# A change to a kernel

A Trainium2 kernel in raw Bass. Each change is traced through the code before it is run; then its result is given, and at the end why.

## The inputs

From the reference program:

~~~python
D_MODEL = 1024
BATCH = 1
SEQ = 1024
DEPTH = 2
CTX_LEN = 256
GRID_W = 64
D_BRANCH = D_MODEL // 2
N_EVEN = (DEPTH + 1) // 2
N_ODD = DEPTH // 2
POOL_WINDOWS = (2, 4, 8, 16)
POOL_GROUP = D_BRANCH // len(POOL_WINDOWS)
SHORT_CONV_W = 3
RWKV_HEAD = 64
RWKV_HEADS = D_BRANCH // RWKV_HEAD
D_DECAY_LORA = 32
D_AAA_LORA = 32
D_GATE_LORA = 96
CONF_CONV_W = 31
EVEN_IN = 6 * D_BRANCH
ODD_IN = 8 * D_BRANCH
NORM_EPS = 1e-6
LNX_EPS = 64e-5
CONF_LN_EPS = 1e-5
_first_inputs = first_inputs
_narrow_inputs = first_inputs
DEPTH_2 = 1
N_ATT_HEADS = 8
ATT_HEAD_DIM = 64
ATT_WIDTH = N_ATT_HEADS * ATT_HEAD_DIM
KV_LATENT = 128
IDX_HEADS = 4
IDX_DIM = 64
TOPK_MAX = 256
Q_BLOCK = 128
N_MLP_GROUPS = 8
MLP_GROUP_DIM = 64
MLP_WIDTH = N_MLP_GROUPS * MLP_GROUP_DIM
CHUNK = 128
MIX_WIDTH = ATT_WIDTH + MLP_WIDTH
D_FF = 2816
DEEPNORM_ALPHA = float((2 * DEPTH_2) ** 0.25)
DEEPNORM_BETA = float((8 * DEPTH_2) ** -0.25)
LN_EPS = 1e-5
_first_inputs_2 = second_inputs
def setup_inputs(seed=0):
    out = dict(first_inputs(seed))
    for name, value in second_inputs(seed + 1).items():
        if name != "x":
            out[name + "_2"] = value
    return out
def setup_inputs(seed=0):
    import zlib
    import numpy as np
    out = dict(_drawn_inputs(seed))
    spreads = {}
    factors = {'kv_norm_g_2': 2.745}
    for name, (base, spread) in spreads.items():
        noise = np.random.default_rng([zlib.crc32(name.encode()), seed]).standard_normal(out[name].shape)
        drawn = base * np.exp(spread * noise) if base else spread * noise
        out[name] = __import__('jax').numpy.asarray(drawn.astype(out[name].dtype))
    for name, factor in factors.items():
        out[name] = (out[name] * factor).astype(out[name].dtype)
    return out
~~~

## The kernel

This version passes the check below. Parts that the changes do not touch are left out, as marked.

~~~python
from contextlib import ExitStack, contextmanager
import itertools
import concourse.bass as bass
import numpy as np
from concourse import mybir
P = 128
D = 1024
KD = D // P
SEQ = 1024
CTX = 256
T = SEQ + CTX
DB = 512
JB = DB // P
LINE = 64
PAD_T = SEQ + 2 + CTX
# ... lines 16 to 22 left out
MAIN_CHUNKS = [(0, 512), (512, 512)]
ALL_CHUNKS = MAIN_CHUNKS + [(SEQ, CTX)]
PAD_CHUNKS = [(0, 512), (512, 512), (1024, PAD_T - 1024)]
POOL_WINDOWS = (2, 4, 8, 16)
N_LEVELS = 6
HALF = 64
# ... lines 29 to 42 left out
        self.base = 0
# ... lines 44 to 63 left out
def program(nc, A):
# ... lines 65 to 69 left out
    dram = lambda name, shape: nc.dram_tensor(name, shape, fp32)
    y_out = dram("y_out", [KD, P, T])
    gate_in = dram("gate_in", [JB, P, SEQ])
    u_pad = dram("u_pad", [JB, P, PAD_T + 2])
    scan_in = dram("scan_in", [8, JB, P, PAD_T])
    gate_o = dram("gate_o", [JB, P, SEQ])
    bonus_o = dram("bonus_o", [JB, P, SEQ])
# ... lines 77 to 79 left out
    S_R, S_K, S_V, S_KK, S_LD0, S_A0, S_LD1, S_A1 = range(8)
    with root:
        def sb(ctx, name, shape):
            return ctx.enter_context(nc.sbuf_tensor(name, shape, fp32))
        def sem(name):
            return Sem(nc, root, name)
        def two_views(ctx, name, shape, dtypes=(fp32, fp32r)):
            at = -(-nc.sbuf_base // 32) * 32
            first = ctx.enter_context(nc.sbuf_tensor(name, shape, dtypes[0]))
            return first, nc.alloc_sbuf_tensor_at(name + "_again", shape, dtypes[1], offset=at)
        PS = root.enter_context(nc.psum_tensor("PS", [P, 8 * 512], fp32))
        def bank(b, n=512, at=0):
            return PS[:, b * 512 + at:b * 512 + at + n]
        xT = sb(root, "xT", [P, KD, T])
# ... lines 94 to 99 stand in the diff
            return vec[:, VCOL[name] + j:VCOL[name] + j + n]
        dve_step, act_step, pool_step = sem("dve_step"), sem("act_step"), sem("pool_step")
        loaded = sem("loaded")
# ... lines 103 to 106 left out
        stored = [sem(f"stored{s}") for s in range(2)]
# ... lines 108 to 111 left out
        landed = [sem(f"landed{s}") for s in range(4)]
        slot_in = [sem(f"slot_in{s}") for s in range(2)]
        slot_free = [sem(f"slot_free{s}") for s in range(2)]
# ... lines 115 to 143 left out
            def square(self, act, gi, n):
                t, w = self.span(gi)
                i = gi * KD + n
                if i >= 2:
                    used, at = divmod(i - 2, KD)
                    if at == KD - 1:
                        act.wait_ge(totalled.h, totalled.base + sum(len(q) for q in self.groups[:used + 1]))
                    else:
                        act.wait_ge(summed.h, summed.base + used * (KD - 1) + at + 1)
                nc.scalar.activation(self.tile(gi, n), xT[:, n, t:t + w], ACT.Square).then_inc(squared.h, 1)
# ... lines 154 to 181 left out
        sq_done, sum_done, std_done, norm_done, mean_done, cen_done = [
            sem(n) for n in ("sq_done", "sum_done", "std_done", "norm_done", "mean_done", "cen_done")]
        def eps_col(e):
            return epsc[:, EPS[e]:EPS[e] + 1]
        class Parts:
            def __init__(self, ctx, name, kt, width):
                self.high = ctx.enter_context(nc.sbuf_tensor(f"{name}_high", [P, kt, width], fp32r))
                self.low = ctx.enter_context(nc.sbuf_tensor(f"{name}_low", [P, kt, width], fp32r))
# ... lines 190 to 193 left out
        class Weights:
            def __init__(self, ctx, name, kt):
                self.raw, self.raw_rest = two_views(ctx, f"{name}_raw", [P, 2, kt, P])
                self.high = ctx.enter_context(nc.sbuf_tensor(f"{name}_wh", [P, 2, kt, P], fp32r))
# ... lines 198 to 483 left out
        def combine_stage(name, ring, w_dram, rhs, chunks, groups, update, squares, norm, primed, following, cut=Cut):
# ... lines 485 to 570 left out
        def deepnorm_update(m, t, w, at, alpha=ALPHA):
            x = xT[:, m, t:t + w]
            return nc.vector.scalar_tensor_tensor(x, x, alpha, PS[:, at:at + w], ALU.mult, ALU.add)
        def in_e_stage(ring, parts, head, following):
# ... lines 575 to 599 left out
            with ExitStack() as ctx:
# ... lines 601 to 612 left out
                with nc.Block("in_e") as block:
# ... lines 614 to 710 left out
                    def _(dve):
# ... lines 712 to 796 left out
                        shift, scale, gate = mods["o"][1], mods["o"][0], mods["o"][2]
# ... lines 798 to 800 left out
                        link(nc.vector.scalar_tensor_tensor(scale[:, :, :], scale[:, :, :], 1.0, both("norm_o", 0), ALU.add,
                                                            ALU.mult))
# ... lines 803 to 817 left out
            ya_stored.base += 16 * JB
# ... lines 819 to 837 stand in the diff
                low1_g = sb(ctx, "low1_g", [P, JB, 96])
                low2 = sb(ctx, "low2", [P, DB])
                low2_g = sb(ctx, "low2_g", [96, DB])
                heads_in = sb(ctx, "heads_in", [P, JB, COPIES])
# ... lines 842 to 930 stand in the diff
                            if j >= 3:
                                act.wait_ge(M["kk_summed"], j - 2)
                            nc.scalar.activation(sq[:, j % 3, :], zk[:, j, :], ACT.Square, scale=v("k_k", j))\
                                .then_inc(M["kk_squared"], 1)
                        def pair(i):
                            j, n, c = pairs[i]
                            t, w = PAD_CHUNKS[c]
                            act.wait_ge(M["pair_done"], 2 * i + 2)
                            if j >= 2 and c == 0:
                                act.wait_ge(lo_stored[j % 2 * 2 + n], 32 * (j // 2))
                                act.wait_ge(bon_made.h, bon_made.base + j - 1)
# ... lines 942 to 974 stand in the diff
                        nc.vector.tensor_scalar(bonus_at[:, :], v("k_a", 0, 4), -2.0, 2.0, ALU.mult, ALU.add)\
                            .then_inc(M["bonus_placed"], 1)
                        for j in range(JB):
# ... lines 978 to 984 stand in the diff
                                mu = (3 + n) * 4 + j
                                o = um[:, n, j, :]
# ... lines 987 to 1030 stand in the diff
                        def low_rank(j):
                            pe.wait_ge(M["mixed"], 3 * j + 3)
                            for c, (t, w) in enumerate(PAD_CHUNKS):
                                for n in range(2):
                                    lo = HALF * n
                                    last = nc.tensor.matmul(PS[lo:lo + HALF, t:t + w], low1[:, j, lo:lo + HALF],
                                                            um[:, n, j, t:t + w], start=j == 0, stop=j == JB - 1,
                                                            skip_group_check=True)
# ... lines 1039 to 1054 stand in the diff
                            j, n, c = pairs[i]
                            t, w = PAD_CHUNKS[c]
                            if i >= 2:
                                pe.wait_ge(M["pair_ready"], 2 * i - 2)
                            for d in range(2):
                                at = 64 * n + 32 * d
# ... lines 1061 to 1125 stand in the diff
            MASKED = 6
            PRODUCTS = 16
# ... lines 1128 to 1138 left out
            with ExitStack() as ctx:
                tin = sb(ctx, "scan_tin", [P, 12, JB, P])
                AR = sb(ctx, "AR", [P, 2, 2, JB, NC, 2, HALF])
# ... lines 1142 to 1160 left out
                ST = sb(ctx, "ST", [P, 2, JB, HALF])
# ... lines 1162 to 1185 left out
                with nc.Block("scan") as block:
                    @block.sync
                    def _(sp):
# ... lines 1189 to 1195 left out
                        def load_turn(fwd, bwd, transposed=None, products=None):
                            for d, (lo, at, t) in enumerate(((4, S_LD0, fwd), (10, S_LD1, bwd))):
                                load_first(lo, at, 1, t, ld_in[d])
                            for n, (lo, count, at, d) in enumerate(PIECES):
# ... lines 1200 to 1203 left out
                                load_first(lo, at, count, (fwd, bwd)[d], scan_in_sem)
# ... lines 1205 to 1207 left out
                        sp.dma_start(masks[:, :, :], A["masks"]).then_inc(loaded.h, 16)
# ... lines 1209 to 1211 left out
                        load_first(9, S_KK, 1, bwd, akk_in)
                        load_first(0, S_R, 3, fwd, rkv_in)
# ... lines 1214 to 1219 stand in the diff
                            load_turn(n * P, SEQ - P - n * P, 8 * turn + 2, turn * PRODUCTS)
                    @block.vector
                    def _(dve):
                        link = Link(dve, dve_step)
                        r, k_, vv, kk, ld, aa = range(6)
# ... lines 1225 to 1376 left out
                    def _(act):
# ... lines 1378 to 1388 left out
                        def copy_turned(g, p, lo, hi):
                            for n in range(lo, hi):
                                act.wait_ge(S["transposed"], g * 8 + (n + 1))
                                nc.scalar.activation(tok[:, p, n // 2, n % 2].rearrange("p j k -> p (j k)"), bank(6 + n % 2),
                                                     ACT.Copy).then_inc(S["tok_ready"], 1)
                        def identities():
                            act.wait_ge(loaded.h, loaded.base + 16)
                            act.wait_ge(pool_step.h, pool_step.base + 2)
                            eye = masks[:, M_EYE].unsqueeze(1).to_broadcast([P, NC * 2 * JB, HALF])
                            for x in (LMB[:, :, :, 0:HALF].rearrange("p c u t -> p (c u) t"),
# ... lines 1399 to 1405 stand in the diff
                            if d == 0:
                                identities()
                        copy_turned(0, 0, 0, 8)
                        def body(g, p, out):
                            last = g == LAST
                            exps = [iter(()) if last else exponentials(g + 1, 1 - p, d) for d in range(2)]
                            def move(dst, src, done, n, ready):
                                act.wait_ge(S[done], n)
                                nc.scalar.activation(dst, src, ACT.Copy).then_inc(S[ready], 1)
# ... lines 1415 to 1514 left out
                            def spread(place, src, lhsT, rhs_, done):
                                for j, h, d in units:
                                    u, at = unit_at(j, h), halves[src(h, d)]
                                    b, n, to = place(h, d)
                                    ins = nc.tensor.matmul(bank(b, HALF, (n + j) * HALF)[halves[to]], lhsT[at, u],
                                                           rhs_[at, u], start=True, stop=True)
                                    if j == JB - 1:
                                        ins.then_inc(S[done], 1)
# ... lines 1523 to 1645 left out
        def rwkv_out_stage(yT, ring, following):
# ... lines 1647 to 1652 left out
            with ExitStack() as ctx:
# ... lines 1654 to 1662 left out
                with nc.Block("rwkv_out") as block:
# ... lines 1664 to 1687 left out
                        def squares_summed(j):
                            pe.wait_ge(rows_kept.h, rows_kept.base + 2 * j + 2)
                            for c, (t, w) in enumerate(MAIN_CHUNKS):
                                last = nc.tensor.matmul(bank(4 + c)[0:NH], heads_in[:, j, :], sq[:, j % 2, t:t + w],
                                                        start=j == 0, stop=j == JB - 1, skip_group_check=True)
                            last.then_inc(heads_summed.h, 1)
# ... lines 1694 to 1733 left out
                    def _(act):
                        for j in range(JB):
# ... lines 1736 to 1740 left out
                            nc.scalar.activation(o[:, j], rows, ACT.Copy, scale=v("lnx_g", j)).then_inc(rows_kept.h, 1)
# ... lines 1742 to 1744 left out
                        for c, (t, w) in enumerate(MAIN_CHUNKS):
                            nc.scalar.activation(rstd[:, t:t + w], bank(4 + c)[0:NH], ACT.Sqrt, scale=1.0 / 64,
                                                 bias=eps_col(64e-5)[0:NH]).then_inc(std_done.h, 1)
                        act.wait_ge(loaded.h, loaded.base + 16)
# ... lines 1749 to 1761 left out
        def in_o_order():
            P1_AT, P2_AT, ZC_AT, ZD_AT = 20, 24, 16, 28
            tiles = [(at + j, kind, j) for j in range(JB) for at, kind in ((P2_AT, "gate"), (P1_AT, "conv"))]
# ... lines 1765 to 1771 stand in the diff
            tiles = in_o_order()
            n_tiles = len(tiles)
            MEAN_AFTER, VAR_AFTER = 24, 26
            MEAN_BANKS, VAR_BANKS = (6, 7), (2, 5)
            kept = {"shift", "plain", "silu", "out"}
            SHIFTED = {1: (S_K, MU_K), 2: (S_V, MU_V), 3: (S_R, MU_R)}
            rested, mixed = gated
# ... lines 1779 to 1782 left out
            def stores_ahead(m):
                return sum(tiles[q][1] in kept for q in range(m % 2, m, 2))
            h = head.t_buf[:, 0].rearrange("p k t -> p (k t)").rearrange("p (j t) -> p j t", j=JB)
            cv = head.t_buf[:, 1].rearrange("p k t -> p (k t)").rearrange("p (j t) -> p j t", j=JB)
            with ExitStack() as ctx:
# ... lines 1788 to 1791 left out
                def shifts_ahead(m):
                    return sum(t[1] == "shift" for t in tiles[:m])
                def psum(m):
                    return PS[:, m % 2 * 1536:m % 2 * 1536 + span(m)]
                with nc.Block("in_o") as block:
                    @block.sync
# ... lines 1798 to 1803 stand in the diff
                        nc.gpsimd.memset(zpad[:, :, SEQ + 1:SEQ + 3], 0.0)
                        nc.gpsimd.memset(zpad[:, :, PAD_T + 1:PAD_T + 2], 0.0).then_inc(pool_step.h, 1)
                    @block.tensor
                    def _(pe):
                        def product(m, c):
# ... lines 1809 to 1814 left out
                            def ready(k):
                                pe.wait_ge(parts_ready.h, parts_ready.base + head.count(c, k))
# ... lines 1817 to 2070 left out
                def rest(q, w):
                    return rests[allocation(q, w) % N_SLOTS]
# ... lines 2073 to 2424 left out
                        def gate(q, c, x, up, ready):
                            dve.wait_ge(silu_done.h, silu_done.base + gate_count(q, c))
                            dve.wait_ge(combined.h, combined_at(q, ready))
                            nc.vector.scalar_tensor_tensor(x, x, 0.5, up, ALU.mult, ALU.mult).then_inc(multiplied.h, 1)
# ... lines 2429 to 2672 left out
                        return {"gate": mT[:, tile % 8 % 4 + 4, :], "value": vz[:, tile % 4, :], "latent": cT[:, :],
                                "query": mT[:, tile % 4, :]}[kind]
# ... lines 2675 to 3334 left out
        ring = Weights(early, "ring_a", KD)
        with ExitStack() as ctx:
            norm_e = Norm(sb(ctx, "norm_e_std", [P, 3, 512]), "norm_e", ALL_CHUNKS, 1e-6, False, *mod_cols("e"), False, 0)
            setup_stage(ring, norm_e, [A["in_e"][0], A["in_e"][1]])
            parts = Parts(ctx, "in_e", KD, T)
            norm_e.place(ctx, parts)
            in_e_stage(ring, parts, norm_e, A["out_e"])
        with ExitStack() as seam:
            norm_o = Norm(sb(seam, "norm_o_std", [P, 3, 512]), "norm_o", ALL_CHUNKS, 1e-6, False, *mod_cols("o"), False, 1)
            with ExitStack() as even:
                yT = sb(even, "yT_e", [P, KD, T])
                combine_stage("out_e", ring, A["out_e"], yT, ALL_CHUNKS, [(0,), (1, 2)], gated_update(mods["e"][2]), True, norm_o,
# ... lines 3347 to 3355 stand in the diff
            ring = Weights(seam, "ring_b", KD)
            final_norm = Norm(std, "final_norm", MAIN_CHUNKS, 1e-6, False, lambda k, c: v("final_g", k), None, True, 1)
# ... lines 3358 to 3374 left out
    before = (i[:, None] < i[None, :])
# ... lines 3376 to 3380 left out
    for at in (0, 32, 64):
# ... lines 3382 to 3409 left out
    def tiles(w, order=None):
# ... lines 3411 to 3448 left out
    A = {n: nc.dram_tensor("in_" + n, x.shape, fp32, kind="ExternalInput").ap() for n, x in a.items()}
# ... lines 3450 to 3454 left out
~~~

## The check

Each version is built for the chip and then run in the instruction-level simulator with its race detector on. The run must end, and the outputs must be finite and agree with the reference within bounds. A version can fail by a data race, a semaphore race, a deadlock, NaN or inf, wrong values, a read of memory that it has not written, or a refusal by the build. The simulator fills memory that was never written with NaN and refuses most reads of bytes that still belong to an earlier tile. The race detector takes semaphore waits and drains, with what follows from them, as order. Queue order serves between TensorE's matmuls and transposes, except in the row-tile case below; on another engine it does not order a compute instruction's write after an earlier compute instruction's read, whatever the distance. It also counts as data races, when nothing orders them, two engines on one PSUM bank and 32-partition quadrant, reads included; two matmuls from different row tiles of one tiling mode into one bank and quadrant; and two Pool instructions in which different Q7 cores both read or both write the same 16 partitions, the cores being counted from each operand's start partition. A wait on an engine's compute instruction covers its earlier compute instructions. Most reads of SBUF or PSUM bytes last written under another tensor's name are refused, padding included.

## Change 1, to the kernel above

~~~diff
--- before.py
+++ after.py
@@ -94,6 +94,8 @@
         vec = sb(root, "vec", [P, NV])
         ident = sb(root, "ident", [P, P])
         avg = sb(root, "avg", [P, P])
+        U_AHEAD = 3
+        U_FIRST_AT = 213888
         MU_R, MU_K, MU_V = range(3)
         mods = {w: [sb(root, f"mod_{w}{m}", [P, KD, 2]) for m in "sbg"] for w in "eo"}
         def v(name, j=0, n=1):
@@ -819,19 +821,23 @@
             yb_stored.base += 16 * JB
             rest_done.base += N_REST
         conv_done, conf_done, y_ready = sem("conv_done"), sem("conf_done"), sem("y_ready")
-        def mix_stage():
+        def mix_stage(u_first):
             NH = 2 * JB
             COPIES = 64 + NH
+            KK_W = -(-PAD_T // 3)
+            KK_CHUNKS = [(c * KK_W, min(KK_W, PAD_T - c * KK_W)) for c in range(3)]
+            KK_FROM = [min(t, PAD_T - KK_W) for t, w in KK_CHUNKS]
+            HID_GATE_BANKS, KK_BANK = (3, 7), 6
             with ExitStack() as ctx:
                 um = sb(ctx, "um", [P, 3, JB, PAD_T])
-                zin = sb(ctx, "zin", [P, JB, PAD_T + 2])
+                zin = sb(ctx, "zin", [P, 2, PAD_T + 2])
                 nb = sb(ctx, "nb", [P, 2, PAD_T])
                 zk = sb(ctx, "mx_k", [P, JB, PAD_T])
                 sq = sb(ctx, "kk_sq", [P, 3, PAD_T])
-                nrm = sb(ctx, "kk_norm", [COPIES, PAD_T])
+                nrm = sb(ctx, "kk_norm", [COPIES, KK_W])
                 hid = sb(ctx, "hid", [P, PAD_T])
                 hid_g = sb(ctx, "hid_g", [96, SEQ])
-                gz = sb(ctx, "gz", [P, 2, SEQ])
+                gz = sb(ctx, "gz", [P, JB, SEQ])
                 bonus_at = sb(ctx, "bonus_at", [P, JB])
                 head_ones = sb(ctx, "head_ones", [P, P])
                 low1 = sb(ctx, "low1", [P, JB, P])
@@ -842,89 +848,112 @@
                 heads_out = sb(ctx, "heads_out", [COPIES, JB, P])
                 lout = um[:, 0:2].rearrange("p n j t -> p (n j) t")
                 kkr = um[:, 2]
-                rows = zin[:, :].rearrange("p j t -> p (j t)")
+                def u_row(j):
+                    return u_first[:, j] if j < U_AHEAD else zin[:, 0]
                 def zr(j):
-                    return rows[:, j % 2 * SEQ:(j % 2 + 1) * SEQ]
+                    return (zin[:, 1, 0:SEQ], sq[:, 0, 0:SEQ], sq[:, 2, 0:SEQ], u_first[:, 2, 0:SEQ])[j]
                 def zv(j):
-                    return rows[:, (2 + j % 3) * SEQ:(3 + j % 3) * SEQ]
+                    return (zin[:, 0, 0:SEQ], sq[:, 1, 0:SEQ], u_first[:, 0, 0:SEQ], u_first[:, 1, 0:SEQ])[j]
                 def bon(j):
                     return nb[:, j % 2, 0:SEQ]
-                GATE_BANKS = (3, 7)
                 pairs = [(j, n, c) for j in range(JB) for c in range(3) for n in range(2)]
+                kk_items = lambda j: [("kk", j, c) for c in range(3)]
+                two_items = lambda kind, j: [(kind, j, c) for c in range(2)]
+                side = (kk_items(0) + two_items("gate", 0) + kk_items(1) + two_items("gate", 1) + kk_items(2)
+                        + two_items("gate", 2) + two_items("bonus", 0) + kk_items(3) + two_items("gate", 3)
+                        + two_items("bonus", 1) + two_items("bonus", 2) + two_items("bonus", 3))
+                side_at = {item: n for n, item in enumerate(side)}
+                def side_bank(n, w):
+                    return bank(4 + n % 4, w)
+                def side_chunk(kind, c):
+                    return (KK_CHUNKS if kind == "kk" else MAIN_CHUNKS)[c]
+                def row_end(kind, j):
+                    return side_at[kind, j, 2 if kind == "kk" else 1] + 1
                 k_in = [sem(f"mx_k_in{j}") for j in range(JB)]
                 rv_in = [sem(f"mx_rv_in{j}") for j in range(JB)]
                 names = ("placed", "rested", "nb_ready", "mixed", "low_done", "hid_ready", "hid_g_ready", "kk_squared",
-                         "kk_summed", "kk_root", "kk_inverse", "kk_spread", "kk_ready", "kk_stored", "pair_done",
-                         "pair_ready", "gate_done", "gate_ready", "bonus_placed")
-                u_in, gz_in, gz_stored, bon_stored = landed, slot_in, slot_free, stored
-                bon_part, bon_made, bon_summed, bon_ready = std_done, norm_done, sum_done, y_ready
+                         "kk_summed", "kk_root", "kk_inverse", "side_done", "side_used", "kk_stored", "pair_done",
+                         "pair_ready", "bonus_placed")
+                u_in, gz_stored, bon_stored = landed, slot_free, stored
+                gz_in = [(slot_in[0], 16), (slot_in[1], 16), (landed[0], 32), (landed[1], 32)]
+                bon_part, bon_made = std_done, norm_done
                 M = {n: sem("mx_" + n).h for n in names}
                 lo_stored = [sem(f"mx_lo_stored{k}").h for k in range(4)]
                 LOUT = (S_LD0, S_LD1, S_A0, S_A1)
                 with nc.Block("mix") as block:
                     @block.sync
                     def _(sp):
-                        def load_gate(j):
-                            sp.dma_start(gz[:, j % 2], gate_in[j]).then_inc(gz_in[j % 2].h, 16)
-                        def load_rows(j):
-                            sp.dma_start(zr(j), scan_in[S_R, j][:, 0:SEQ]).then_inc(rv_in[j].h, 16)
-                            sp.dma_start(zv(j), scan_in[S_V, j][:, 0:SEQ]).then_inc(rv_in[j].h, 16)
-                        def store_rates(j, n):
-                            for d in range(2):
-                                sp.dma_start(scan_in[LOUT[2 * n + d], j], lout[:, (j % 2) * 4 + 2 * n + d, :])\
-                                    .then_inc(lo_stored[j % 2 * 2 + n], 16)
-                        def store_bonus(j):
-                            sp.wait_ge(bon_ready.h, bon_ready.base + j + 1)
-                            sp.dma_start(bonus_o[j], zv(j)).then_inc(bon_stored[j % 2].h, 16)
-                        for j in range(JB):
-                            sp.dma_start(zin[:, j], u_pad[j]).then_inc(u_in[j].h, 16)
-                            if j == 0:
-                                sp.dma_start(low1[:, :, :], A["low1"]).then_inc(loaded.h, 16)
-                                sp.dma_start(low1_g[:, :, :], A["low1_g"]).then_inc(loaded.h, 16)
-                        for j in range(JB):
-                            sp.dma_start(zk[:, j], scan_in[S_K, j]).then_inc(k_in[j].h, 16)
-                            if j == 0:
-                                sp.wait_ge(stored[1].h, stored[1].base)
-                                sp.dma_start(heads_in[:, :, :], A["heads_in_3"]).then_inc(M["placed"], 16)
-                                sp.dma_start(heads_out[:, :, :], A["heads_out_3"]).then_inc(M["placed"], 16)
-                                sp.dma_start(low2[:, :], A["low2"]).then_inc(M["placed"], 16)
-                                sp.dma_start(low2_g[:, :], A["low2_g"]).then_inc(M["placed"], 16)
-                                sp.dma_start(head_ones[:, :], A["head_ones"]).then_inc(M["placed"], 16)
-                        load_gate(0)
-                        load_gate(1)
-                        sp.wait_ge(M["mixed"], 3 * JB)
-                        load_rows(0)
-                        load_rows(1)
-                        for j in range(JB):
-                            sp.wait_ge(M["gate_ready"], 2 * j + 2)
-                            sp.dma_start(gate_o[j], gz[:, j % 2]).then_inc(gz_stored[j % 2].h, 16)
-                            if j:
-                                store_bonus(j - 1)
+                        def load_row(to, which, j):
+                            sp.dma_start(to, scan_in[which, j][:, 0:SEQ]).then_inc(rv_in[j].h, 16)
+                        def store_rates(j):
                             for n in range(2):
                                 sp.wait_ge(M["pair_ready"], 12 * j + 10 + 2 * n)
-                                store_rates(j, n)
-                            sp.wait_ge(M["kk_ready"], j + 1)
+                                for d in range(2):
+                                    sp.dma_start(scan_in[LOUT[2 * n + d], j], lout[:, (j % 2) * 4 + 2 * n + d, :])\
+                                        .then_inc(lo_stored[j % 2 * 2 + n], 16)
+                        def store_kk(j):
+                            sp.wait_ge(M["side_used"], row_end("kk", j))
                             sp.dma_start(scan_in[S_KK, j], kkr[:, j, :]).then_inc(M["kk_stored"], 16)
-                            if 1 <= j < JB - 1:
-                                if j >= 2:
-                                    sp.wait_ge(bon_stored[j % 2].h, bon_stored[j % 2].base + 16 * (j // 2))
-                                load_rows(j + 1)
-                            if j + 2 < JB:
-                                sp.wait_ge(gz_stored[j % 2].h, gz_stored[j % 2].base + 16)
-                                load_gate(j + 2)
-                        store_bonus(JB - 1)
+                        def store_gate(j):
+                            sp.wait_ge(M["side_used"], row_end("gate", j))
+                            sp.dma_start(gate_o[j], gz[:, j]).then_inc(gz_stored[j % 2].h, 16)
+                        def store_bonus(j):
+                            sp.wait_ge(M["side_used"], row_end("bonus", j))
+                            sp.dma_start(bonus_o[j], zv(j)).then_inc(bon_stored[j % 2].h, 16)
+                        sp.dma_start(low1[:, :, :], A["low1"]).then_inc(loaded.h, 16)
+                        sp.dma_start(low1_g[:, :, :], A["low1_g"]).then_inc(loaded.h, 16)
+                        sp.dma_start(zk[:, 0], scan_in[S_K, 0]).then_inc(k_in[0].h, 16)
+                        sp.dma_start(zin[:, 0], u_pad[3]).then_inc(u_in[3].h, 16)
+                        sp.dma_start(heads_in[:, :, :], A["heads_in_3"]).then_inc(M["placed"], 16)
+                        for j in range(1, JB):
+                            sp.dma_start(zk[:, j], scan_in[S_K, j]).then_inc(k_in[j].h, 16)
+                        sp.dma_start(heads_out[:, :, :], A["heads_out_3"]).then_inc(M["placed"], 16)
+                        sp.dma_start(low2[:, :], A["low2"]).then_inc(M["placed"], 16)
+                        sp.dma_start(low2_g[:, :], A["low2_g"]).then_inc(M["placed"], 16)
+                        sp.dma_start(head_ones[:, :], A["head_ones"]).then_inc(M["placed"], 16)
+                        for q in stored:
+                            sp.wait_ge(q.h, q.base)
+                        sp.dma_start(gz[:, 0], gate_in[0]).then_inc(gz_in[0][0].h, 16)
+                        load_row(zr(0), S_R, 0)
+                        sp.wait_ge(M["mixed"], 6)
+                        for j in range(1, JB):
+                            sp.dma_start(gz[:, j], gate_in[j]).then_inc(gz_in[j][0].h, 16)
+                        sp.wait_ge(M["mixed"], 3 * JB)
+                        load_row(zv(0), S_V, 0)
+                        sp.wait_ge(M["kk_summed"], JB)
+                        for j in range(1, JB):
+                            load_row(zr(j), S_R, j)
+                            load_row(zv(j), S_V, j)
+                        store_kk(0)
+                        store_gate(0)
+                        store_kk(1)
+                        store_rates(0)
+                        store_gate(1)
+                        store_kk(2)
+                        store_rates(1)
+                        store_gate(2)
+                        store_bonus(0)
+                        store_kk(3)
+                        store_rates(2)
+                        store_gate(3)
+                        store_bonus(1)
+                        store_rates(3)
+                        for j in (2, 3):
+                            store_bonus(j)
                         sp.wait_ge(M["kk_stored"], 16 * JB)
                         for q in lo_stored:
                             sp.wait_ge(q, 32 * JB // 2)
-                        for q in gz_stored + bon_stored[0:1]:
+                        for q in gz_stored:
                             sp.wait_ge(q.h, q.base + 16 * (JB // 2))
+                        for q in bon_stored:
+                            sp.wait_ge(q.h, q.base + 16)
                     @block.scalar
                     def _(act):
                         def rest(j):
                             act.wait_ge(u_in[j].h, u_in[j].base + 16)
                             for n in range(3):
                                 mu = (3 + n) * 4 + j
-                                nc.scalar.activation(um[:, n, j, :], zin[:, j, 1:PAD_T + 1], ACT.Copy,
+                                nc.scalar.activation(um[:, n, j, :], u_row(j)[:, 1:PAD_T + 1], ACT.Copy,
                                                      scale=mu_rest[:, mu:mu + 1]).then_inc(M["rested"], 1)
                         def square(j):
                             act.wait_ge(k_in[j].h, 16)
@@ -942,33 +971,35 @@
                             for d in range(2):
                                 nc.scalar.activation(lout[:, (j % 2) * 4 + 2 * n + d, t:t + w], bank(2 * n + d, w), ACT.Sigmoid,
                                                      bias=v(("w0", "a0")[n], d * 4 + j)).then_inc(M["pair_ready"], 1)
-                        for j in range(3):
-                            rest(j)
+                        def bonus_part(j):
+                            act.wait_ge(M["pair_ready"], 12 * j + 8)
+                            act.wait_ge(M["mixed"], 3 * JB)
+                            act.wait_ge(M["bonus_placed"], 1)
+                            if j >= 2:
+                                act.wait_ge(M["side_done"], row_end("bonus", j - 2))
+                            nc.scalar.activation(bon(j), lout[:, j % 2 * 4 + 3, 0:SEQ], ACT.Identity,
+                                                 bias=bonus_at[:, j:j + 1], scale=v("k_a", j)).then_inc(bon_part.h, 1)
+                        rest(0)
+                        rest(1)
                         square(0)
+                        rest(2)
+                        square(1)
                         rest(3)
-                        for j in range(1, JB):
-                            square(j)
+                        square(2)
+                        square(3)
+                        act.wait_ge(M["kk_summed"], JB)
+                        nc.scalar.activation(nrm[:, :], bank(KK_BANK, KK_W)[0:COPIES], ACT.Sqrt).then_inc(M["kk_root"], 1)
                         act.wait_ge(M["low_done"], 2)
                         nc.scalar.activation(hid[0:HALF, :], PS[0:HALF, 0:PAD_T], ACT.Tanh).then_inc(M["hid_ready"], 1)
                         for c, (t, w) in enumerate(MAIN_CHUNKS):
                             act.wait_ge(M["low_done"], 3 + c)
-                            nc.scalar.activation(hid_g[:, t:t + w], bank(GATE_BANKS[c])[0:96], ACT.Sigmoid)\
+                            nc.scalar.activation(hid_g[:, t:t + w], bank(HID_GATE_BANKS[c])[0:96], ACT.Sigmoid)\
                                 .then_inc(M["hid_g_ready"], 1)
                         for j in range(JB):
                             for i in range(6 * j, 6 * j + 6):
                                 pair(i)
-                                if i == 1:
-                                    act.wait_ge(M["kk_summed"], JB)
-                                    nc.scalar.activation(nrm[:, :], PS[0:COPIES, 4 * 512:4 * 512 + PAD_T], ACT.Sqrt)\
-                                        .then_inc(M["kk_root"], 1)
-                                if i % 6 == 3:
-                                    act.wait_ge(M["pair_ready"], 2 * i + 2)
-                                    act.wait_ge(M["mixed"], 3 * JB)
-                                    act.wait_ge(M["bonus_placed"], 1)
-                                    if j >= 2:
-                                        act.wait_ge(bon_summed.h, bon_summed.base + j - 1)
-                                    nc.scalar.activation(bon(j), lout[:, j % 2 * 4 + 3, 0:SEQ], ACT.Identity,
-                                                         bias=bonus_at[:, j:j + 1], scale=v("k_a", j)).then_inc(bon_part.h, 1)
+                                if i % 6 == (5 if j == 2 else 3):
+                                    bonus_part(j)
                     @block.vector
                     def _(dve):
                         link = Link(dve, dve_step)
@@ -978,7 +1009,7 @@
                             dve.wait_ge(u_in[j].h, u_in[j].base + 16)
                             if j >= 2:
                                 dve.wait_ge(M["mixed"], 3 * (j - 1))
-                            nc.vector.tensor_tensor(nb[:, j % 2, :], zin[:, j, 0:PAD_T], zin[:, j, 2:PAD_T + 2], ALU.add)\
+                            nc.vector.tensor_tensor(nb[:, j % 2, :], u_row(j)[:, 0:PAD_T], u_row(j)[:, 2:PAD_T + 2], ALU.add)\
                                 .then_inc(M["nb_ready"], 1)
                             dve.wait_ge(M["nb_ready"], j + 1)
                             for n in range(3):
@@ -987,44 +1018,56 @@
                                 dve.wait_ge(M["rested"], 3 * j + n + 1)
                                 nc.vector.scalar_tensor_tensor(o, nb[:, j % 2, :], mu_half[:, mu:mu + 1], o, ALU.mult,
                                                                ALU.add).then_inc(M["mixed"], 1)
+                        dve.wait_ge(M["kk_root"], 1)
+                        nc.vector.tensor_scalar(nrm[:, :], nrm[:, :], 1e-12, None, ALU.max).then_inc(M["kk_root"], 1)
+                        dve.wait_ge(M["kk_root"], 2)
+                        nc.vector.reciprocal(nrm[:, :], nrm[:, :]).then_inc(M["kk_inverse"], 1)
                         dve.wait_ge(M["low_done"], 2)
                         nc.vector.tensor_copy(hid[HALF:P, :], PS[HALF:P, 0:PAD_T]).then_inc(M["hid_ready"], 1)
-                        def gated_rows(j, c):
-                            t, w = MAIN_CHUNKS[c]
-                            dve.wait_ge(gz_in[j % 2].h, gz_in[j % 2].base + 16 * (j // 2 + 1))
-                            dve.wait_ge(M["gate_done"], 2 * j + c + 1)
-                            x = gz[:, j % 2, t:t + w]
-                            nc.vector.tensor_tensor(x, x, bank(7, w), ALU.mult).then_inc(M["gate_ready"], 1)
                         def bonus(j):
                             x = bon(j)
                             dve.wait_ge(bon_part.h, bon_part.base + j + 1)
                             dve.wait_ge(rv_in[j].h, 32)
-                            dve.wait_ge(k_in[j].h, 16)
                             link(nc.vector.scalar_tensor_tensor(x, lout[:, j % 2 * 4 + 2, 0:SEQ], v("k_a", j), x, ALU.mult,
                                                                 ALU.add))
                             link(nc.vector.tensor_tensor(x, x, zk[:, j, 0:SEQ], ALU.mult))
                             nc.vector.scalar_tensor_tensor(x, x, v("r_k", j), zr(j), ALU.mult, ALU.mult)\
                                 .then_inc(bon_made.h, 1)
-                        def bonus_rows(j):
-                            dve.wait_ge(bon_summed.h, bon_summed.base + j + 1)
-                            nc.vector.tensor_tensor(zv(j), PS[:, 4 * 512:4 * 512 + SEQ], zv(j), ALU.mult)\
-                                .then_inc(bon_ready.h, 1)
+                        def scaled_rows(kind, j):
+                            for c in range(3 if kind == "kk" else 2):
+                                n = side_at[kind, j, c]
+                                t, w = side_chunk(kind, c)
+                                dve.wait_ge(M["side_done"], n + 1)
+                                if kind == "kk":
+                                    ins = nc.vector.scalar_tensor_tensor(kkr[:, j, t:t + w], zk[:, j, t:t + w], v("k_k", j),
+                                                                         side_bank(n, w), ALU.mult, ALU.mult)
+                                else:
+                                    x = (gz[:, j] if kind == "gate" else zv(j))[:, t:t + w]
+                                    ins = nc.vector.tensor_tensor(x, x, side_bank(n, w), ALU.mult)
+                                ins.then_inc(M["side_used"], 1)
+                        def gated_rows(j):
+                            q, count = gz_in[j]
+                            dve.wait_ge(q.h, q.base + count)
+                            scaled_rows("gate", j)
                         for j in range(JB):
-                            gated_rows(j, 0)
-                            if j == 0:
-                                dve.wait_ge(M["kk_root"], 1)
-                                nc.vector.tensor_scalar(nrm[:, :], nrm[:, :], 1e-12, None, ALU.max).then_inc(M["kk_root"], 1)
-                                dve.wait_ge(M["kk_root"], 2)
-                                nc.vector.reciprocal(nrm[:, :], nrm[:, :]).then_inc(M["kk_inverse"], 1)
-                            gated_rows(j, 1)
-                            if j:
-                                bonus_rows(j - 1)
-                            dve.wait_ge(M["kk_spread"], j + 1)
-                            nc.vector.scalar_tensor_tensor(kkr[:, j, :], zk[:, j, :], v("k_k", j),
-                                                           PS[:, 4 * 512:4 * 512 + PAD_T], ALU.mult, ALU.mult)\
-                                .then_inc(M["kk_ready"], 1)
-                            bonus(j)
-                        bonus_rows(JB - 1)
+                            dve.wait_ge(k_in[j].h, 16)
+                        dve.wait_ge(M["low_done"], 4)
+                        scaled_rows("kk", 0)
+                        gated_rows(0)
+                        scaled_rows("kk", 1)
+                        bonus(0)
+                        gated_rows(1)
+                        scaled_rows("kk", 2)
+                        bonus(1)
+                        gated_rows(2)
+                        scaled_rows("bonus", 0)
+                        scaled_rows("kk", 3)
+                        bonus(2)
+                        gated_rows(3)
+                        scaled_rows("bonus", 1)
+                        bonus(3)
+                        scaled_rows("bonus", 2)
+                        scaled_rows("bonus", 3)
                         link.end()
                     @block.tensor
                     def _(pe):
@@ -1039,16 +1082,17 @@
                                     if j == JB - 1 and c == 2:
                                         last.then_inc(M["low_done"], 1)
                             for c, (t, w) in enumerate(MAIN_CHUNKS):
-                                last = nc.tensor.matmul(bank(GATE_BANKS[c])[0:96], low1_g[:, j, :],
+                                last = nc.tensor.matmul(bank(HID_GATE_BANKS[c])[0:96], low1_g[:, j, :],
                                                         um[:, 2, j, t:t + w], start=j == 0, stop=j == JB - 1,
                                                         skip_group_check=True)
                                 if j == JB - 1:
                                     last.then_inc(M["low_done"], 1)
                         def squares_summed(j):
                             pe.wait_ge(M["kk_squared"], j + 1)
-                            for c, (t, w) in enumerate(PAD_CHUNKS):
-                                last = nc.tensor.matmul(PS[0:COPIES, 4 * 512 + t:4 * 512 + t + w], heads_in[:, j, :],
-                                                        sq[:, j % 3, t:t + w], start=j == 0, stop=j == JB - 1,
+                            for c, t in enumerate(KK_FROM):
+                                at, end = 32 * c, min(32 * c + 32, COPIES)
+                                last = nc.tensor.matmul(bank(KK_BANK, KK_W)[at:end], heads_in[:, j, at:end],
+                                                        sq[:, j % 3, t:t + KK_W], start=j == 0, stop=j == JB - 1,
                                                         skip_group_check=True)
                             last.then_inc(M["kk_summed"], 1)
                         def pair(i):
@@ -1061,65 +1105,51 @@
                                 nc.tensor.matmul(bank(2 * n + d, w), low2[at:at + 32, j * P:j * P + P],
                                                  hid[at:at + 32, t:t + w], start=True, stop=True)\
                                     .then_inc(M["pair_done"], 1)
-                        def spread(j):
-                            if j == 0:
-                                pe.wait_ge(M["kk_inverse"], 1)
+                        def side_product(kind, j, c):
+                            n = side_at[kind, j, c]
+                            t, w = side_chunk(kind, c)
+                            if n >= 4:
+                                pe.wait_ge(M["side_used"], n - 3)
+                            if kind == "kk":
+                                at = slice(32 * c, 32 * c + NH)
+                                ins = nc.tensor.matmul(side_bank(n, w), heads_out[at, j, :], nrm[at, KK_W - w:KK_W], start=True, stop=True)
+                            elif kind == "gate":
+                                ins = nc.tensor.matmul(side_bank(n, w), low2_g[:, j * P:j * P + P], hid_g[:, t:t + w],
+                                                       start=True, stop=True)
                             else:
-                                pe.wait_ge(M["kk_ready"], j)
-                                pe.wait_ge(bon_ready.h, bon_ready.base + j)
-                            for c, (t, w) in enumerate(PAD_CHUNKS):
-                                at = slice(32 * c, 32 * c + NH)
-                                last = nc.tensor.matmul(PS[:, 4 * 512 + t:4 * 512 + t + w], heads_out[at, j, :],
-                                                        nrm[at, t:t + w], start=True, stop=True)
-                            last.then_inc(M["kk_spread"], 1)
-                        def gate(j, c):
-                            t, w = MAIN_CHUNKS[c]
-                            if j or c:
-                                pe.wait_ge(M["gate_ready"], 2 * j + c)
-                            nc.tensor.matmul(bank(7, w), low2_g[:, j * P:j * P + P], hid_g[:, t:t + w], start=True,
-                                             stop=True).then_inc(M["gate_done"], 1)
-                        def bonus_sums(j):
-                            pe.wait_ge(bon_made.h, bon_made.base + j + 1)
-                            pe.wait_ge(M["kk_ready"], j + 1)
-                            for c, (t, w) in enumerate(MAIN_CHUNKS):
-                                last = nc.tensor.matmul(bank(4 + c), head_ones[:, :], bon(j)[:, t:t + w], start=True, stop=True)
-                            last.then_inc(bon_summed.h, 1)
+                                pe.wait_ge(bon_made.h, bon_made.base + j + 1)
+                                ins = nc.tensor.matmul(side_bank(n, w), head_ones[:, :], bon(j)[:, t:t + w], start=True, stop=True)
+                            ins.then_inc(M["side_done"], 1)
                         pe.wait_ge(loaded.h, loaded.base + 32)
-                        for j in range(3):
-                            low_rank(j)
+                        low_rank(0)
+                        low_rank(1)
                         pe.wait_ge(M["placed"], 80)
                         squares_summed(0)
+                        low_rank(2)
+                        squares_summed(1)
+                        squares_summed(2)
+                        squares_summed(3)
                         low_rank(3)
-                        squares_summed(1)
+                        pe.wait_ge(M["kk_inverse"], 1)
+                        for c in range(2):
+                            side_product("kk", 0, c)
                         pe.wait_ge(M["hid_ready"], 2)
                         pair(0)
+                        side_product("kk", 0, 2)
                         pe.wait_ge(M["hid_g_ready"], 2)
-                        pair(1)
-                        squares_summed(2)
-                        squares_summed(3)
-                        gate(0, 0)
-                        for i in range(2, 6):
-                            pair(i)
-                        gate(0, 1)
-                        spread(0)
-                        for j in range(1, JB):
-                            for i in range(6 * j, 6 * j + 6):
+                        for n, item in enumerate(side[3:]):
+                            i = n + 1
+                            if i < len(pairs):
                                 pair(i)
-                                if i % 6 == 1:
-                                    gate(j, 0)
-                                if i % 6 == 3:
-                                    gate(j, 1)
-                                    bonus_sums(j - 1)
-                            spread(j)
-                        bonus_sums(JB - 1)
+                            side_product(*item)
             loaded.base += 32
-            for q in u_in:
+            for n, q in enumerate(u_in):
+                q.base += 32 if n < 2 else 16
+            for q in slot_in:
                 q.base += 16
-            for q in gz_in:
-                q.base += 32
             for q in gz_stored + bon_stored:
                 q.base += 16 * (JB // 2)
-            for q in (bon_part, bon_made, bon_summed, bon_ready):
+            for q in (bon_part, bon_made):
                 q.base += JB
         def scan_stage():
             NC = P // HALF
@@ -1214,6 +1244,8 @@
                         load_first(6, S_R, 3, bwd, rkv_in)
                         sp.wait_ge(S["transposed"], 2)
                         load_turn(CTX_AT + P, CTX_AT)
+                        for q in stored:
+                            sp.wait_ge(q.h, q.base)
                         for n in range(MAIN_TURNS):
                             turn = CTX_TURNS + n - 1
                             sp.wait_ge(S["transposed"], 8 * turn + 2)
@@ -1399,7 +1431,6 @@
                                       X0[:, :].rearrange("p c u t -> p (c u) t"),
                                       XT0[:, :].rearrange("p c u t -> p (c u) t")):
                                 nc.scalar.activation(x, eye, ACT.Copy)
-                        act.wait_ge(stored[1].h, stored[1].base)
                         for d in range(2):
                             for _ in exponentials(0, 0, d):
                                 pass
@@ -1765,7 +1796,7 @@
             tiles += [(at + j, "shift", j) for at in (4, 8, 12) for j in range(JB)]
             tiles += [(j, "plain", j) for j in range(JB)]
             return tiles + [(ZC_AT + j, "silu", j) for j in range(JB)] + [(ZD_AT + j, "out", j) for j in range(JB)]
-        def in_o_stage(ring, parts, head):
+        def in_o_stage(ring, parts, head, u_first):
             HALF_TAPS = 15
             TAPS = 2 * HALF_TAPS + 1
             TAPS_A_TILE = 6
@@ -1798,6 +1829,10 @@
                     def _(sp):
                         for m in range(2, n_tiles):
                             ring.load(sp, m // 2, m % 2, A["in_o"][tiles[m][0]])
+                        for m, (tile, kind, j) in enumerate(tiles):
+                            if kind == "plain" and j < U_AHEAD:
+                                sp.wait_ge(stored[m % 2].h, stored[m % 2].base + 16 * (stores_ahead(m) + 1))
+                                sp.dma_start(u_first[:, j], u_pad[j]).then_inc(landed[j].h, 16)
                     @block.gpsimd
                     def _(pool):
                         nc.gpsimd.memset(zpad[:, :, 0:1], 0.0)
@@ -3347,9 +3382,10 @@
                               True, first_in_o, LoadedCut)
             parts = Parts(seam, "in_o", KD, T)
             norm_o.place(seam, parts)
-            in_o_stage(ring, parts, norm_o)
+            u_first = nc.alloc_sbuf_tensor_at("u_first", [P, U_AHEAD, PAD_T + 2], fp32, offset=U_FIRST_AT)
+            in_o_stage(ring, parts, norm_o, u_first)
         early.close()
-        mix_stage()
+        mix_stage(u_first)
         scan_stage()
         with ExitStack() as seam:
             std = sb(seam, "norm_std", [P, 2, 512])
~~~

### Trace

1. Diff, hunk by hunk.
- Root: `U_AHEAD = 3`, `U_FIRST_AT = 213888`.
- Mix buffers: `zin` 4→2 rows, `nrm` width 428, `gz` 2→4 rows. `zr`/`zv` are mapped onto `zin`, `sq`, `u_first`. A `side` list goes through banks 4..7, with the counters `side_done`/`side_used`.
- Mix sync queue: reordered loads and stores, with new end waits on `bon_stored`.
- Mix ACT, DVE, PE: `rest`/`square` order, the `kk` sum in bank 6, `bonus_part`, `scaled_rows`, `side_product`.
- Bases: `landed` +32/+32/+16/+16, `slot_in` +16, stores +32.
- Scan: the sync queue waits on `stored`; the ACT wait on `stored[1]` goes.
- in_o: the sync queue loads `u_first`, incrementing `landed[j]`. Then the calls.

2. Space of `u_first`. Its bytes are 3·1284·4 = 15408, so it ends at 229296, 80 below 224 KiB (229376). The Trainium skill (SBUF) reckons about 208 KiB usable after a descriptor scratch. Where that scratch lies, or whether this build keeps one, is not printed. The mix tensors sum to 156688 bytes, less than the old 162184. Whether in_o or scan tensors reach above 213888 is in left-out lines.

3. `u_first` before its first read. `dma_start(u_first[:, j], u_pad[j])` follows a wait on `stored[m % 2]` for 16·(`stores_ahead(m)`+1), j = 0..2. `rest(j)` and the neighbour sum both wait `u_in[j].base + 16`. Row 3 goes to `zin[:, 0]` under `landed[3]`. `u_row(j)` gives the matching tensor, so names and writers agree.

4. Does `landed[0]` mix increments? `gz[:, 2]` increments it a second time, after `sp.wait_ge(M["mixed"], 6)`. Mixed 6 means DVE finished j = 0 and 1, which itself required ACT's `rested` 6. Every wait for 16 on `landed[0]` and `landed[1]` has passed by then. The wait for 32 is the full count. Closed by that `mixed` wait.

5. The `kk` sum. `KK_W` = ceil(1282/3) = 428; chunks (0,428), (428,428), (856,426); starts 0, 428, 854. For c = 2 the spread reads `nrm[at, 2:428]`, time 856 to 1281: right. Outputs are partitions 0:32, 32:64, 64:72 of bank 6, three column tiles in three quadrants. The Trainium skill (PSUM) makes the zero region bank × quadrants, so the three groups with `start=j == 0` do not clear one another. All 72 partitions read by the Sqrt are written.

6. PSUM banks. Low rank uses 0..2, hidden gate 3 and 7, squares 6. Side item 0 is bank 4, 1 is bank 5, both free. Item 2 (bank 6) follows `kk_inverse`, which follows the Sqrt. Item 3 (bank 7) follows `hid_g_ready` 2, as does pair 1 with bank 3. Item n ≥ 4 waits `side_used` ≥ n−3, so item n−4 in that bank has been consumed; this also keeps row tiles of `kk` apart.

7. Deadlock? Side order: kk0 0–2, gate0 3–4, kk1 5–7, gate1 8–9, kk2 10–12, gate2 13–14, bonus0 15–16, kk3 17–19, gate3 20–21, bonus1 22–23, bonus2 24–25, bonus3 26–27. PE runs pair n−2 before item n from 3 on. DVE's order is the same with `bonus(j)` between.
- First: `bonus(0)` before gate1 needs pair 3, issued before item 5.
- Middle: `bonus_part(2)` follows pair 17 and wants `side_done` 17; item 16 was issued before pair 15. `bonus(2)` precedes gate3, and pair 17 is issued before item 19.
- Last: `bonus_part(3)` after pair 21 wants `side_done` 24, that is item 23, issued after pair 21, and pair 22 comes later. Pair 23 wants `pair_ready` 44, pair 21. No cycle.
- The sync queue reaches `store_rates(0)` after kk1 (`side_used` 8), well before ACT's pair 12 wants it; `store_rates(1)` after kk2, before pair 18.

8. Reused rows. `zv(0)` over `zin[:, 0]` is loaded after `mixed` 12; `sq` rows after `kk_summed` 4; `u_first` rows also after `mixed` 12. `kkr` is written after `low_done` 4, so PE's reads of `um[:, 2]` are finished. Bonus in `nb` is written after `mixed` 12, and for j ≥ 2 after the bonus product of j−2. All ordered.

9. Early loads. The removed `sp.wait_ge(stored[1].h, stored[1].base)` stood before `heads_in`; now it comes after `zk` and the constants. Their DRAM sources, kernel inputs aside, were stored earlier; whether their SBUF bytes lie over the source of an in-flight in_o store cannot be read from the printed lines.

10. Bonus stores at the end. `store_bonus(j)` does `.then_inc(bon_stored[j % 2].h, 16)`; j = 0 and 2 share `stored[0]`, j = 1 and 3 share `stored[1]`. The stage ends with
`for q in bon_stored: sp.wait_ge(q.h, q.base + 16)`,
while all four stores are already issued: each semaphore is to reach base+32. Is store 0 complete before store 2 is issued? Between them the sync queue waits on `side_used` and `pair_ready` only. ACT, DVE and PE wait on `lo_stored`, `side_*`, `bon_*`, never on `stored`. The removed code waited `bon_stored[j % 2]` before further row loads, and its end wait for `stored[0]` took the full count. So nothing orders the two.

11. Meaning of that wait. The Trainium skill (DMA) says that two DMAs in flight on one semaphore make a partial count ambiguous, since the later one's early completions fill it, and that completion is not FIFO per issuing engine. So, taken alone, base+16 could be met by store 0, by store 2, or by a mixture. It should mean that store 0 has left `zin[:, 0]` and store 1 has left `sq[:, 1]`, bytes that the closing of the stage frees. Taken alone, it does not. By contrast `gz_stored` waits for base+32, `kk_stored` for 64, `lo_stored` for 64: full counts. The bonus wait is the odd one.

12. Later cover. Scan waits the full `q.base` only before main turns, after earlier scan loads, and ACT's wait is gone. It cannot make the earlier wait unambiguous.

13. Weighing. Values, PSUM and slot order trace clean. The certain defect on every schedule is the wait for 16 with two unordered increments of 16 on `stored[0]` and `stored[1]`, a semaphore race; a data race on freed bytes is its consequence and may be named instead. Unseen placement around 213888 and the earlier constant loads stay open. The forecast is a semaphore race, with some chance that the detector accepts the two stores of one queue as ordered.

Verdict before the run: it fails with a semaphore race (chance of passing: 38 in 100).

### Result

The version passed the check. It also gave the right result on a Trainium2 chip.

## Why change 1 passed

A near version failed with a data race:

~~~text
RaceCondition: Single-core race (core 0)
WRITE(um) without proper synchronization with prior op WRITE(um) which is DVE instruction #649, but this WRITE is only synchronized with DVE instructions through #647.
[cut]
~~~

From that version to this one:

~~~diff
--- before.py
+++ after.py
@@ -826,5 +826,6 @@
             COPIES = 64 + NH
             KK_W = -(-PAD_T // 3)
-            KK_CHUNKS = [(min(c * KK_W, PAD_T - KK_W), KK_W) for c in range(3)]
+            KK_CHUNKS = [(c * KK_W, min(KK_W, PAD_T - c * KK_W)) for c in range(3)]
+            KK_FROM = [min(t, PAD_T - KK_W) for t, w in KK_CHUNKS]
             HID_GATE_BANKS, KK_BANK = (3, 7), 6
             with ExitStack() as ctx:
@@ -1089,8 +1090,8 @@
                         def squares_summed(j):
                             pe.wait_ge(M["kk_squared"], j + 1)
-                            for c, (t, w) in enumerate(KK_CHUNKS):
+                            for c, t in enumerate(KK_FROM):
                                 at, end = 32 * c, min(32 * c + 32, COPIES)
-                                last = nc.tensor.matmul(bank(KK_BANK, w)[at:end], heads_in[:, j, at:end],
-                                                        sq[:, j % 3, t:t + w], start=j == 0, stop=j == JB - 1,
+                                last = nc.tensor.matmul(bank(KK_BANK, KK_W)[at:end], heads_in[:, j, at:end],
+                                                        sq[:, j % 3, t:t + KK_W], start=j == 0, stop=j == JB - 1,
                                                         skip_group_check=True)
                             last.then_inc(M["kk_summed"], 1)
@@ -1112,5 +1113,5 @@
                             if kind == "kk":
                                 at = slice(32 * c, 32 * c + NH)
-                                ins = nc.tensor.matmul(side_bank(n, w), heads_out[at, j, :], nrm[at, 0:w], start=True, stop=True)
+                                ins = nc.tensor.matmul(side_bank(n, w), heads_out[at, j, :], nrm[at, KK_W - w:KK_W], start=True, stop=True)
                             elif kind == "gate":
                                 ins = nc.tensor.matmul(side_bank(n, w), low2_g[:, j * P:j * P + P], hid_g[:, t:t + w],
~~~

The closest place to a fault is the three-way split of the `kk` row. `scaled_rows` writes `kkr[:, j, t:t + w]` three times on DVE with no wait on its own earlier write. With `KK_CHUNKS` giving (0,428), (428,428), (856,426), the writes are disjoint.

The near version's `min(c * KK_W, PAD_T - KK_W)` put the third at 854, so columns 854 and 855 were written twice. `kkr` is `um[:, 2]`, hence `WRITE(um)` against `WRITE(um)`. The pair is likely item 1 (#649) and item 2 of row 0. The latest DVE instruction that PE waits on before item 2 is behind `hid_ready` 2, which covers DVE's `tensor_copy` into `hid`, likely #647; the two `kk` writes between stay unordered. The rule, from the message, is that overlapping writes on DVE need a synchronization.

`KK_FROM` keeps the squares at 854 with full width, so all 428 columns that the Sqrt reads are written; `nrm[at, KK_W - w:KK_W]` then skips the two repeated columns.

The wait for base+16 on the bonus stores was accepted: before it the sync queue waits `kk_stored` 64 and every `lo_stored` 64, full counts that include stores issued behind bonus stores 0 and 1 on the same queue and the same 16 engines; for the last two, scan waits the full `q.base` before its main turns.

The trace in hindsight. Step 10 lists the waits and stores correctly, but step 11 took `sp.wait_ge(q.h, q.base + 16)` for a fault, and step 13 called it a semaphore race and "the certain defect on every schedule". Step 13 expected the checker to reject two increments of 16 from stores issued in order on one queue, though it left some chance that it would not; the pass shows that it did not reject them here. The printed code suggests the intent: 16 is for the first store of each pair, from stage tensors, while `zv(2)` and `zv(3)` lie in `u_first`, allocated outside the stage, and `sp.wait_ge(q.h, q.base)` in scan covers them. Step 12 dismissed that wait without noting these sources.

The passing version still has the wait. The DMA page says a partial count over two in-flight DMAs is ambiguous, but also that each engine's increment lands after its earlier writes; here the full counts waited before it, `kk_stored` 64 and `lo_stored` 64, already show stores 0 and 1 landed.

Step 5 stated the disjoint chunks and the 2:428 slice correctly, but checked values only. No step asked whether DVE's successive `kkr` writes overlap.

To carry over. When a row is cut into equal pieces that do not divide its width, check that the pieces written by one VectorE instruction after another are disjoint, even where overlapping reads are harmless. Before calling a partial DMA count a fault, list which full counts the same engine has already waited for, and whether they show the counted stores landed, as those of stores issued later on the same queue and the same engines do here.
